# A change to a kernel

A Trainium2 kernel in raw Bass. Each change is traced through the code before it is run; then its result is given, and at the end why.

## The inputs

From the reference program:

~~~python
D_MODEL = 1024
BATCH = 1
SEQ = 512
DEPTH = 2
DEC_BATCH = 8
DEC_SEQ = 8
PAST_LEN = 2048
PAGE_SIZE = 128
N_A = DEPTH // 2
N_B = DEPTH - N_A
MEM_W = D_MODEL // 4
H_MEM = 4
MEM_HD = MEM_W // H_MEM
N_MEM = 256
RET_HD = 128
H_RET = (D_MODEL - MEM_W) // RET_HD
RET_W = H_RET * RET_HD
RET_CHUNK = 128
V_HD = 128
H_MLA = (D_MODEL - MEM_W) // V_HD
MLA_W = H_MLA * V_HD
Q_LORA = 384
KV_LORA = 256
NOPE = 128
ROPE = 64
Q_BLOCK = 128
D_FF = 4 * D_MODEL
ROPE_BASE = 10000.0
EPS = 1e-6
kernel_name = 'yoco_retention_mla_memory_decoder_step'
F32 = jnp.float32
~~~

The reference program's inputs, by name, type and shape:

~~~text
x_prompt: float32 [1, 512, 1024]
x_sample: float32 [8, 8, 1024]
mem_prompt: float32 [1, 256, 1024]
state_ret: float32 [1, 8, 6, 128, 128]
cache_mla: float32 [160, 128, 320]
cache_mem_k: float32 [2, 8, 256, 4, 64]
cache_mem_v: float32 [2, 8, 256, 4, 64]
page_table: int32 [8, 16]
a_norm1: float32 [1, 1024]
a_w_in: float32 [1, 1024, 3328]
a_w_out: float32 [1, 1024, 1024]
b_norm1: float32 [1, 1024]
b_w_in: float32 [1, 1024, 640]
b_q_norm: float32 [1, 384]
b_w_qb: float32 [1, 384, 1152]
b_w_out: float32 [1, 1024, 1024]
kv_norm: float32 [1024]
w_dkv: float32 [1024, 320]
kv_a_norm: float32 [256]
w_uk: float32 [6, 256, 128]
w_uv: float32 [6, 256, 128]
mem_norm: float32 [2, 1024]
w_mem_k: float32 [2, 1024, 256]
w_mem_v: float32 [2, 1024, 256]
mlp_norm: float32 [2, 1024]
w_up: float32 [2, 1024, 4096]
w_down: float32 [2, 4096, 1024]
final_norm: float32 [1024]
~~~

## The kernel

This version passes the check below. Parts that the changes do not touch are left out, as marked.

~~~python
from contextlib import ExitStack
import numpy as np
import concourse.bass as bass
from concourse import mybir
F32 = mybir.dt.float32
F32R = mybir.dt.float32r
I32 = mybir.dt.int32
ALU = mybir.AluOpType
ACT = mybir.ActivationFunctionType
AX = mybir.AxisListType.X
P = 128
D = 1024
KD = D // P
SEQ, NB, TS = 512, 8, 8
NS = NB * TS
ROWS = SEQ + NS
# ... lines 17 to 21 left out
H_MLA, Q_LORA, KV, NOPE, ROPE = 6, 384, 256, 128, 64
CKR = KV + ROPE
# ... lines 24 to 31 left out
TURNS = RT + 1 + H_MLA
MEM_UNITS = 2 * RT
UNITS = MEM_UNITS + RT * H_MLA
CHUNKS = 16
PAIRS = NB // 2
ITEMS = H_MLA + 2 * RT
HT = H_MLA * TS
SLOT = [0] + [(1, 2, 3, 0, 4)[(n - 1) % 5] for n in range(1, CHUNKS)]
GROUP = 8
NGROUP = D_FF // (GROUP * P)
NEW = NS
CHUNK = 512
# ... lines 44 to 67 left out
A_XH = A_RES + ACTS
# ... lines 69 to 74 left out
A_KT = A_WL + NSPLIT * KD * P * 4
A_MROW = A_KT + DEPTH * 2 * NMEM * 4
A_IDENT = A_MROW + DEPTH * 2 * 512 * 4
# ... lines 78 to 80 left out
A_RSTD = A_VEC + 256
A_SS = A_RSTD + TILE
# ... lines 83 to 117 left out
def build(nc, t, o):
    with ExitStack() as ctx:
        def sb(name, shape, dtype, where):
            size = int(np.prod(shape[1:])) * 4
# ... lines 122 to 135 left out
        ident = sb("ident", [P, P], F32, A_IDENT)
# ... lines 137 to 190 left out
        qr = takeB("qr", [P, H_MLA // 2, ROWS])
# ... lines 192 to 197 left out
        qs = takeB("qs", [P, 6, NB, HT])
        ropeCb = sb("ropeCb", [P, ROWS], F32, qs0 + 1024)
        ropeSb = sb("ropeSb", [P, ROWS], F32, qs0 + 1024 + TILE)
        rqs = sb("rqs", [P, NS], F32, A_SS + 4096)
# ... lines 202 to 229 left out
        CH = 8 * CKR * 4
        page_at = [(w, w + CH // 2) for w in (A_XL + 3 * TILE, A_RAW, A_RAW + CH, A_RAW + 2 * CH)] + [(crow_at, A_RSTD + 8192)]
        pages = [[sb(f"pages{n}_{bb}", [P, 4, CKR], F32, page_at[n][bb]) for bb in range(2)] for n in range(5)]
        cTs = [sb(f"cTs{n}", [P, 20, P], F32, A_XH + n * CH) for n in range(2)]
        mE = sb("mE", [P, 2, CHUNK], F32, A_XH + 2 * CH)
        mPT = sb("mPT", [P, 2, CHUNK], F32, A_RSTD)
        sE = sb("sE", [P, 2, CHUNK], F32, A_RSTD + 4096)
# ... lines 237 to 240 left out
        sO = sb("sO", [P, KV], F32, A_KT + 1024)
# ... lines 242 to 244 left out
        ps = ctx.enter_context(nc.psum_tensor("ps", [P, 8, 512], F32))
# ... lines 246 to 253 left out
        dve_own, act_own = sem("dve_own"), sem("act_own")
# ... lines 255 to 275 left out
        r_rows, r_act, r_dve, r_sc, r_masked, r_kv, r_st, r_up, r_state, r_o = (
            sem(f"r_{n}") for n in ("rows", "act", "dve", "sc", "masked", "kv", "st", "up", "state", "o"))
        r_var, r_std, r_norm, r_back, r_mix, r_hi, r_lo = (
            sem(f"r_{n}") for n in ("var", "std", "norm", "back", "mix", "hi", "lo"))
        b_in, uk_in, uk_tr, uk_T = sem("b_in"), sem("uk_in"), sem("uk_tr"), sem("uk_T")
# ... lines 281 to 284 left out
        ab_ps, l_q = sem("ab_ps"), sem("l_q")
        u_half, u_sc, u_max, u_exp, u_norm, u_tr, u_pt, u_pv, u_hi, u_lo = (
            sem(f"u_{n}") for n in ("half", "sc", "max", "exp", "norm", "tr", "pt", "pv", "hi", "lo"))
        pg_in = [[sem(f"pg_in{n}_{bb}") for bb in range(2)] for n in range(5)]
        uv_in, uvs_in, table_in = sem("uv_in"), sem("uvs_in"), sem("table_in")
        l_tr, l_keys_act, l_keys_dve, l_new, l_probs, l_back, l_sc, l_max, l_exp, l_alpha, l_pv, l_o, l_fin = (
            sem(f"l_{n}") for n in ("tr", "keys_act", "keys_dve", "new", "probs", "back", "sc", "max", "exp", "alpha", "pv", "o", "fin"))
# ... lines 292 to 296 left out
        def chunk_step(n):
            return 5 * (n // 4) + 1 + n % 4
        t_order = []
# ... lines 300 to 311 left out
        t_at = {what: x for x, what in enumerate(t_order)}
        def t_done(what):
            kind, n, u = what
            if kind == "keys":
                return (l_keys_dve, n + 1) if u == 3 else (l_keys_act, 4 * n + min(u, 3) + 1)
            return {"new": l_new, "probs": l_probs, "back": l_back}[kind], n + 1
# ... lines 318 to 322 left out
        def _(sp):
# ... lines 324 to 363 left out
            def load_pages(n):
                for bb in range(2):
                    for g in range(4):
                        e = (2 * (n // 4) + bb) * NPAGES + 4 * (n % 4) + g
                        page = sp.value_load(table[0:1, e:e + 1], min_val=0, max_val=t["cache_mla"].shape[0] - 1)
                        sp.dma_start(pages[SLOT[n]][bb][:, g, :],
                                     t["cache_mla"][bass.ds(page, 1), :, :].rearrange("a p n -> p (a n)")).then_inc(pg_in[SLOT[n]][bb], 16)
# ... lines 371 to 384 left out
            for n in range(1, CHUNKS):
                before = [x for x in range(n) if SLOT[x] == SLOT[n]]
                if before:
                    sp.wait_ge(l_pv, chunk_step(before[-1]) + 1)
# ... lines 389 to 392 left out
            sp.wait_ge(l_pv, chunk_step(12) + 1)
# ... lines 394 to 409 left out
        def _(pool):
# ... lines 411 to 416 left out
            def sample_memory(layer):
                m = mem[layer]
                def keys(b):
                    if b >= 4:
                        pool.wait_ge(ms_tr, NB * layer + b - 3)
                    pool.dma_start(m["kc"][:, b % 4], t["cache_mem_k"][layer, b].rearrange("(r p) h d -> p r (h d)", p=P)).then_inc(ms_kc[b % 4], 16)
# ... lines 423 to 469 left out
            pool.wait_ge(l_sc, chunk_step(14) + 1)
# ... lines 471 to 473 left out
        def _(pe):
            mm = pe.matmul
            def dense(m, hi, lo, n=HALF, i=None, ready=None, k=None, part=None, half=None, final=None):
# ... lines 477 to 495 left out
                if final in part:
                    last.then_inc(left_ready if half == 0 else acc_ready, 1)
# ... lines 498 to 520 left out
            def row_scales():
# ... lines 522 to 526 left out
                mm(ps[:, 7, 0:NS], ones[0:NS, :], t1[0:NS, SEQ:ROWS], start=True, stop=True).then_inc(ss_ps, 1)
# ... lines 528 to 549 left out
            def kv_to_rows(m):
# ... lines 551 to 553 left out
                else:
                    pe.wait_ge(ms_kT, NB)
# ... lines 556 to 581 left out
            def sample_keys(layer, b):
                kc = mem[layer]["kc"]
                pe.wait_ge(ms_kc[b % 4], 16 * (2 * layer + b // 4 + 1))
                if b >= 2:
                    pe.wait_ge(ms_kT, NB * layer + b - 1)
# ... lines 587 to 596 left out
            def sample_scores(layer, g):
                G, mb = 2 * layer + g, mem[layer]
                pe.wait_ge(ms_kT, NB * layer + 4 * g + 4)
# ... lines 600 to 629 left out
            def ret_rows(h):
# ... lines 631 to 640 left out
                mm(ps[0:NS, 6, 256:256 + NS], zk[:, SEQ:ROWS], zq[:, SEQ:ROWS], start=True, stop=True).then_inc(r_rows, 1)
# ... lines 642 to 647 left out
            def ret_kv(h):
# ... lines 649 to 653 left out
                for half in range(2):
                    rows = slice(32 * half, 32 * half + 32)
                    mm(ps[rows, 6, 0:P], aTs[:, rows], vrs[:, :], start=True, stop=False)
                for b in range(NB // 2):
                    for half in range(2):
                        rows = slice(32 * half, 32 * half + 32)
                        last = mm(ps[rows, 6, 0:P], qexp[:, 4 * half + b, :], s0[:, 4 * half + b, :], start=False, stop=(b == NB // 2 - 1))
                last.then_inc(r_kv, 1)
            def ret_update(h):
                pe.wait_ge(r_masked, h + 1)
                pe.wait_ge(r_st, h + 1)
                for half in range(2):
                    rows = slice(32 * half, 32 * half + 32)
# ... lines 667 to 675 left out
            def ret_back(h):
# ... lines 677 to 679 left out
                pe.transpose(ps[:, 6, 0:NS], onorm[0:NS, RT, :], ident[0:NS, 0:NS]).then_inc(r_back, 1)
# ... lines 681 to 829 left out
            mm(ps[:, 4, 0:NS], ones[:, :], ss[:, SEQ:ROWS], start=True, stop=True).then_inc(ss_ps, 1)
# ... lines 831 to 857 left out
            def turn(n):
                if n == 0:
                    pe.wait_ge(c_done, 1)
                    pe.wait_ge(ms_kT, 2 * NB)
                if n >= 2:
                    pe.wait_ge(*((c_row, n - 1) if n - 2 <= RT else (uk_T, n - 1 - (RT + 1))))
                bank = 4 + n % 2
                if n <= RT:
                    rows = P if n < RT else NS
                    for c in range(2):
                        pe.transpose(ps[0:rows, bank, P * c:P * c + P], cT[:, c, P * n:P * n + rows], ident[:, :])
                    pe.transpose(ps[0:rows, bank, 2 * P:2 * P + 64], krz[0:64, 0, P * n:P * n + rows], ident[0:64, 0:64]).then_inc(c_tr, 1)
                elif n < TURNS:
                    if n == RT + 1:
                        pe.wait_ge(uk_in, 32)
                    for c in range(2):
                        last = pe.transpose(ps[:, bank, P * c:P * c + P], uk[:, c, n - RT - 1, :], ident[:, :])
# ... lines 875 to 880 left out
            def key_or_value(e):
                if e >= 4:
                    pe.wait_ge((kv_act, kv_dve)[e % 2], (e - 4) // 2 + 1)
                for c in range(2):
                    if e < H_MLA:
                        last = mm(ps[:, e % 4, 0:SEQ], uk[:, c, e, :], cT[:, c, 0:SEQ], start=(c == 0), stop=(c == 1))
                    else:
                        r, half = (e - H_MLA) // 2, (e - H_MLA) % 2
# ... lines 889 to 898 stand in the diff
            pe.wait_ge(ms_lo, 4)
            for c in range(2):
# ... lines 901 to 906 stand in the diff
                if not 0 <= q < MEM_UNITS:
                    return
                if q >= 2:
                    pe.wait_ge(u_exp, q - 1)
                i, b = q // 2, q % 2
                mm(ps[:, q % 2, 0:256], qm[0:64, b, P * i:P * i + P], kT[0:64, 1, b, :], start=True, stop=True).then_inc(u_half, 1)
            def unit_scores(q):
# ... lines 914 to 921 left out
                else:
                    i, h = (q - MEM_UNITS) // H_MLA, (q - MEM_UNITS) % H_MLA
                    keys = P * (i + 1)
                    mm(ps[:, q % 2, 0:keys], qn[:, h, P * i:P * i + P], kn[:, h, 0:keys], start=True, stop=False)
                    last = mm(ps[:, q % 2, 0:keys], qr[:, h // 2, P * i:P * i + P], krz[:, h % 2, 0:keys], start=False, stop=True)
                last.then_inc(u_sc, 1)
            def unit_turn(q):
# ... lines 929 to 933 left out
                if q < MEM_UNITS:
                    for r in range(2):
                        for a in range(2):
                            last = pe.transpose(ps[:, 2, P * (2 * r + a):P * (2 * r + a) + P],
                                                mE[:, q % 2, 256 * a + P * r:256 * a + P * r + P], ident[:, :])
                else:
                    for j in range((q - MEM_UNITS) // H_MLA + 1):
                        last = pe.transpose(ps[:, 2, P * j:P * j + P], mE[:, q % 2, P * j:P * j + P], ident[:, :])
                last.then_inc(u_tr, 1)
            def unit_values(q):
# ... lines 944 to 951 left out
                            h = a + 2 * (q % 2)
                            last = mm(ps[64 * a:64 * a + 64, 3, 0:P], mrow[:, 1, r, MEM_W + 64 * h:MEM_W + 64 * h + 64],
                                      mPT[:, q % 2, 256 * r + P * a:256 * r + P * a + P], start=(r == 0), stop=(r == 1))
                else:
                    i, h = (q - MEM_UNITS) // H_MLA, (q - MEM_UNITS) % H_MLA
# ... lines 957 to 989 stand in the diff
                pair, s = n // 4, 5 * (n // 4)
                pe.wait_ge(l_q, 1)
                if s:
                    pe.wait_ge(l_exp, s)
                for c in range(3):
                    for bb in range(2):
                        kk = cT[:, c, SEQ:ROWS] if c < 2 else krz[:, 0, SEQ:ROWS]
                        last = mm(ps[64 * bb:64 * bb + HT, 6, 0:NEW], qs[:, c, 2 * pair + bb, :], kk, start=(c == 0), stop=(c == 2))
                last.then_inc(l_sc, 1)
            def page_scores(n):
                if not 0 <= n < CHUNKS:
                    return
                s = chunk_step(n)
                pe.wait_ge(l_q, 2)
                pe.wait_ge(l_exp, s)
                pe.wait_ge(l_keys_act, 4 * n + 4)
                pe.wait_ge(l_keys_dve, n + 1)
                for odd in range(2):
                    for c in range(3):
                        for bb in range(2):
                            x = 10 * bb + 2 * (2 * odd + c)
                            last = mm(ps[64 * bb:64 * bb + HT, 6, :].rearrange("p (g o k) -> p o g k", g=2, o=2)[:, odd],
                                      qs[:, 3 * odd + c, 2 * (n // 4) + bb, :], cTs[n % 2][:, x:x + 2, :],
                                      start=(c == 0), stop=(c == 2))
                last.then_inc(l_sc, 1)
            def new_values(n):
                if not (0 <= n < CHUNKS and n % 4 == 0):
# ... lines 1017 to 1021 left out
                for bb in range(2):
                    last = mm(ps[64 * bb:64 * bb + 64, 7, 0:KV], sPT[0:NEW, s % 2, 0, 64 * bb:64 * bb + 64], crow[0:NS, RT, 0:KV],
                              start=True, stop=True)
                last.then_inc(l_pv, 1)
            def page_values(n):
                if not 0 <= n < CHUNKS:
                    return
                s = chunk_step(n)
                pe.wait_ge(l_probs, n + 1)
                pe.wait_ge(l_o, s)
                for g in range(4):
                    for bb in range(2):
# ... lines 1034 to 1051 stand in the diff
                new_values(n - 1)
                turned("keys", n, 4)
                unit_scores(2 * (n + 1))
                if n % 4 == 2 and n > 2:
                    turned("back", n // 4 - 1)
                unit_turn(2 * n)
                turned("probs", n - 1)
# ... lines 1059 to 1061 left out
            dense(M_OUT[1], tiles(mh), tiles(ml), half=0)
            turned("back", PAIRS - 1)
            dense(M_OUT[1] + 1, tiles(mh), tiles(ml), half=0)
            pe.wait_ge(uvs_in, 32)
            pe.wait_ge(l_back, PAIRS)
            pe.wait_ge(l_exp, 5 * PAIRS)
# ... lines 1068 to 1072 left out
            for first, stop in ((0, 2), (2, RT + 1)):
# ... lines 1074 to 1076 left out
                for r in range(first, stop):
                    rows = P if r < RT else NS
                    last = mm(ps[0:rows, 7, 64 * r:64 * r + 64], ss[:, P * r:P * r + rows], ones[:, 0:64], start=True, stop=True)
# ... lines 1080 to 1082 left out
                for n in range(2 * first, 2 * stop):
                    r, g = n // 2, n % 2
                    rows = P if r < RT else NS
                    if n >= 7:
                        pe.wait_ge((y_row_dve, y_row_act)[(n - 7) % 2], (n - 7) // 2 + 1)
                    for j in range(4):
                        last = pe.transpose(ps[0:rows, (n + 4) % 7, P * j:P * j + P], ytmp[:, 4 * g + j, P * r:P * r + rows], ident[:, :])
                    last.then_inc(y_tr, 1)
        @block.scalar
        def _(act):
            own = Count(act_own)
            def do(ins, count=own):
                ins.then_inc(count.sem, 1)
                count.n += 1
                act.wait_ge(count.sem, count.value())
            C = {s: Count(s) for s in (whi_ready, q_free, x_hi, sq_ready, h_hi, std_ready, mem_hi, kv_rows, gate_tanh, me_exp, me_pt,
                                       me_hi, ms_kT, ms_exp, ms_pt, ms_hi, r_act, r_std, r_hi, qa_hi, res_act, memT_taken,
                                       kv_act, u_exp, u_pt, u_hi, l_keys_act, l_new, l_exp, l_alpha, uv_hi, y_ready, y_rms, y_row_act, y_sq)}
            f = act.activation
            def w_head(m, i=None):
# ... lines 1103 to 1106 left out
                do(f(wh[:, m % 2, 0:k, :], raw[:, m % NRAW, 0:k, :], ACT.Copy), C[whi_ready])
# ... lines 1108 to 1117 left out
            def head(dst, src, g, count):
                do(f(dst, src, ACT.Copy, scale=gain[:, g:g + 1]), count)
# ... lines 1120 to 1126 left out
            def x_squares(r):
                act.wait_ge(x_in[r], 16)
                rows, src = (P, xrow[:, r, :]) if r < RT else (NS, xsrow[:, :])
# ... lines 1130 to 1165 left out
            def sample_keys(layer, b):
                act.wait_ge(ms_tr, NB * layer + b + 1)
# ... lines 1168 to 1297 left out
            def out_and_mlp(layer, g_next):
# ... lines 1299 to 1307 left out
                def group(base, i=None):
# ... lines 1309 to 1314 left out
                    for j in range(KD):
                        m = m0 + base + GROUP + j
                        if last and m == M_END - 1:
                            for c in range(2):
# ... lines 1319 to 1323 left out
                                do(f(ytmp[:, j, part], res[:, j, part], ACT.Copy, scale=gain[:, G_FIN + j:G_FIN + j + 1]), C[y_ready])
                        elif last:
# ... lines 1326 to 1329 left out
                            else:
                                do(f(ytmp[:, j, :], res[:, j, :], ACT.Copy, scale=gain[:, G_FIN + j:G_FIN + j + 1]), C[y_ready])
# ... lines 1332 to 1358 left out
            do(f(rqs[:, :], ps[:, 4, 0:NS], ACT.Sqrt, bias=EPS, scale=1.0 / Q_LORA))
            do(f(vec[:, 42:42 + RT], ps[:, 5, 0:64 * RT:64], ACT.Sqrt, bias=EPS, scale=1.0 / Q_LORA), C[std_ready])
            def qb_tile(n):
# ... lines 1362 to 1371 left out
                if j < H_MLA:
                    act.wait_ge(acc_ready, m + 1)
                    do(f(halves(qn[:, j, :]), acc(m), ACT.Copy), C[q_free])
# ... lines 1375 to 1387 left out
            sample_keys(1, 6)
            sample_keys(1, 7)
            qb_tile(5)
            qb_tile(6)
            sample_exp(1, 1)
            qb_tile(7)
# ... lines 1394 to 1402 stand in the diff
                else:
                    r, half = (e - H_MLA) // 2, (e - H_MLA) % 2
                    do(f(vrowB[:, r, 3 * P * half:3 * P * half + 3 * P], ps[:, e % 4, 0:3 * P], ACT.Copy), C[kv_act])
            def unit_exp(q):
                if not 0 <= q < UNITS:
# ... lines 1408 to 1417 left out
                else:
                    i = (q - MEM_UNITS) // H_MLA
                    keys = P * (i + 1)
                    do(f(mE[:, q % 2, 0:keys], ps[:, q % 2, 0:keys], ACT.Exp, bias=vec[:, v + 4:v + 5], scale=vec[:, 48 + i:49 + i],
                         accum_out=vec[:, v + 8:v + 9]), C[u_exp])
            def unit_turn(q):
# ... lines 1424 to 1428 left out
                keys = CHUNK if q < MEM_UNITS else P * ((q - MEM_UNITS) // H_MLA + 1)
                do(f(mPT[:, q % 2, 0:keys], ps[:, 2, 0:keys], ACT.Copy), C[u_pt])
            def unit_values(q):
                if not 0 <= q < UNITS:
                    return
# ... lines 1434 to 1447 stand in the diff
                x, s = t_at["new", n // 4, 0], 5 * (n // 4)
                act.wait_ge(l_tr, x + 1)
                if s >= 2:
                    act.wait_ge(l_pv, s - 1)
                do(f(sPT[0:NEW, s % 2, 0, :], ps[0:NEW, 4 + x % 2, 0:P], ACT.Copy), C[l_new])
            def sample_exp(s):
                act.wait_ge(l_max, s + 1)
                if s >= 2:
                    old = t_at["new", (s - 2) // 5, 0] if (s - 2) % 5 == 0 else t_at["probs", 4 * ((s - 2) // 5) + (s - 2) % 5 - 1, 0]
                    act.wait_ge(l_tr, old + 1)
                    act.wait_ge(l_o, s - 1)
                width = CHUNK if s % 5 else NEW
                do(f(sE[:, s % 2, 0:width], ps[:, 6, 0:width], ACT.Exp, bias=vec[:, 32 + s % 3:33 + s % 3], scale=MLA_SCALE,
                     accum_out=vec[:, 36 + s % 2:37 + s % 2]), C[l_exp])
# ... lines 1462 to 1474 stand in the diff
                unit_values(2 * (n - 1))
                unit_turn(2 * (n - 1) + 1)
                keys(n, 4)
                if 0 <= n < CHUNKS and n % 4 == 0:
                    sample_exp(5 * (n // 4))
                unit_exp(2 * n + 1)
                unit_exp(2 * (n + 1))
            unit_values(UNITS - 1)
            act.wait_ge(l_pv, chunk_step(13) + 1)
# ... lines 1484 to 1486 left out
            do(f(mh[:, 0:H_MLA, SEQ:ROWS], ps[:, 6, 0:H_MLA * NS].rearrange("p (h r) -> p h r", h=H_MLA), ACT.Copy), C[uv_hi])
            out_and_mlp(1, None)
            for first, stop in ((0, 2), (2, RT + 1)):
# ... lines 1490 to 1495 left out
                for r in range(first, stop):
                    rows = P if r < RT else NS
                    act.wait_ge(y_tr, 2 * r + 2)
                    do(f(yrow[r][0:rows, 512:D], ps[0:rows, (2 * r + 5) % 7, :], ACT.Copy, scale=vec[0:rows, 56 + r:57 + r]), C[y_row_act])
                    dst = o["y_p"][0, P * r:P * r + P, 512:D] if r < RT else o["y_s"].rearrange("b t d -> (b t) d")[:, 512:D]
                    act.dma_start(dst, yrow[r][0:rows, 512:D]).then_inc(y_out_act, 16)
        @block.vector
        def _(dve):
            own = Count(dve_own)
            def do(ins, count=own):
                ins.then_inc(count.sem, 1)
                count.n += 1
                dve.wait_ge(count.sem, count.value())
            C = {s: Count(s) for s in (wlo_ready, acc_free, diag_ready, scale_taken, sq_used, mem_lo, x_lo, h_lo,
                                       me_max, me_norm, me_lo, ms_q, ms_max, ms_o, ms_lo, r_dve, r_masked, r_st, r_state, r_var, r_norm, r_mix, r_lo,
                                       c_done, c_row, qa_lo, qr_ready, uk_T, kv_dve, l_q, u_max, u_norm, u_lo,
                                       l_keys_dve, l_probs, l_back, l_max, l_o, l_fin, uv_lo, y_inv, y_row_dve, y_res, y_ss)}
            tt, stt, ts, copy = dve.tensor_tensor, dve.scalar_tensor_tensor, dve.tensor_scalar, dve.tensor_copy
            def w_tail(m, i=None):
                dve.wait_ge(whi_ready, at(m + 1, i))
                k = k_tiles(m)
                do(tt(wl[:, m % 2, 0:k, :], raw[:, m % NRAW, 0:k, :], wh[:, m % 2, 0:k, :].bitcast(F32), ALU.subtract), C[wlo_ready])
            def tail(dst, src, g, hi, count):
                do(stt(dst, src, gain[:, g:g + 1], hi.bitcast(F32), ALU.mult, ALU.subtract), count)
            def add_squares(first, n=ROWS):
                dve.wait_ge(sq_ready, C[sq_used].n + 1)
                if first is None:
                    do(tt(ss[:, 0:n], ss[:, 0:n], sq[:, 0:n], ALU.add), C[sq_used])
# ... lines 1524 to 1530 left out
            def scaled(m, out, r):
                dve.wait_ge(acc_ready, m + 1)
                do(tt(halves(out), acc(m), halves(r), ALU.mult), C[acc_free])
# ... lines 1534 to 1648 left out
            def ret_out(h):
                def rows(n):
# ... lines 1651 to 1664 left out
            def ret_back(h):
                dve.wait_ge(r_back, h + 1)
                turned = ps[:, 5:7, :].rearrange("p a b -> p (a b)")[:, 0:ROWS]
# ... lines 1668 to 1838 left out
            def rotary(m, outs, r, signal, between=None):
                dve.wait_ge(acc_ready, m + 1)
                do(tt(halves(t1[:, :]), acc(m), halves(ropeCb[:, :]), ALU.mult))
                if between is not None and between < M_OUT[1]:
                    w_tail(between)
                for a in range(4):
                    b = 32 * (a ^ 1)
                    do(tt(halves(t2[32 * a:32 * a + 32, :]), acc(m)[b:b + 32], halves(ropeSb[b:b + 32, :]), ALU.mult), C[acc_free] if a == 3 else own)
                if r is None:
                    do(tt(outs, t1[:, :], t2[:, :], ALU.add), signal)
                    return
                do(tt(t1[:, :], t1[:, :], t2[:, :], ALU.add))
                for nth, (out, a, b) in enumerate(outs):
                    do(tt(out, t1[a:b, :], r[a:b, :], ALU.mult), signal if nth == len(outs) - 1 else own)
            dve.wait_ge(b_in, 16 * 4)
            for m in range(M_KV, M_QB):
# ... lines 1855 to 1862 left out
                elif m == M_KV + 2:
                    do(dve.memset(krz[:, :, :], 0.0))
                    rotary(m, ((krz[0:64, 0, :], 0, 64), (krz[64:P, 1, :], 64, P)), rstd[:, :], own)
                elif m < M_BIN + 3:
# ... lines 1867 to 1881 left out
            def qb_tile(n):
                m, j = M_QB + n, QB[n]
                if n == 0:
                    w_tail(m + 1)
                    invert(6, rqs[:, :])
                    rows = vec[:, 42:42 + RT]
                    do(dve.reciprocal(rows, rows))
                    do(ts(vec[:, 48:48 + RT], rows, MLA_SCALE, None, ALU.mult))
                    do(ts(vec[:, 52:52 + RT], rows, -MLA_SCALE, None, ALU.mult))
                if j >= H_MLA:
                    rotary(m, qr[:, j - H_MLA, :], None, C[qr_ready], m + 2)
                elif m + 2 < M_OUT[1]:
# ... lines 1894 to 1902 left out
            sample_norm(1, 0)
            sample_max(1, 1)
            qb_tile(6)
            sample_sum(1, 1)
            sample_low(1, 0)
# ... lines 1908 to 1916 stand in the diff
                    do(copy(crow[0:rows, k, :], ps[0:rows, 4 + k % 2, 0:CKR]), C[c_row])
                elif k < TURNS:
                    dve.wait_ge(uk_tr, k - RT)
                    do(copy(ukT[:, k - RT - 1, :], ps[:, 4 + k % 2, 0:KV]), C[uk_T])
                if k % 2:
                    dve.wait_ge(kv_ps, k + 1)
                    if k < H_MLA:
                        do(copy(kn[:, k, :], ps[:, k % 4, 0:SEQ]), C[kv_dve])
# ... lines 1925 to 1953 stand in the diff
                v = 16 * (q % 2)
                dve.wait_ge(u_sc, q + 1)
                if q < MEM_UNITS:
                    do(dve.reduce_max(vec[:, v:v + 2], ps[:, q % 2, :].rearrange("p (b m) -> p b m", b=2), AX))
                    do(ts(vec[:, v + 4:v + 6], vec[:, v:v + 2], -MEM_SCALE, None, ALU.mult), C[u_max])
                else:
                    i = (q - MEM_UNITS) // H_MLA
                    last = ps[:, q % 2, P * i:P * i + P]
                    do(tt(last, last, diag[:, :], ALU.add))
                    do(dve.reduce_max(vec[:, v:v + 1], ps[:, q % 2, 0:P * (i + 1)], AX))
                    do(ts(vec[:, v + 4:v + 5], vec[:, v:v + 1], vec[:, 52 + i:53 + i], None, ALU.mult), C[u_max])
            def unit_norm(q):
# ... lines 1966 to 1969 left out
                if q < MEM_UNITS:
                    do(dve.reciprocal(vec[:, v + 12:v + 14], vec[:, v + 8:v + 10]))
                    E = mE[:, q % 2, :].rearrange("p (b m) -> p b m", b=2)
                    do(tt(E, E, vec[:, v + 12:v + 14].unsqueeze(2).to_broadcast([P, 2, NMEM]), ALU.mult), C[u_norm])
# ... lines 1974 to 1977 left out
            def unit_values(q):
# ... lines 1979 to 1982 left out
                do(tt(ml[:, h, P * i:P * i + P], ps[:, 3, 0:P], mh[:, h, P * i:P * i + P].bitcast(F32), ALU.subtract), C[u_lo])
            def keys(n, u):
                if not 0 <= n < CHUNKS:
                    return
                x = t_at["keys", n, u]
                dve.wait_ge(l_tr, x + 1)
                if n >= 2:
                    dve.wait_ge(l_sc, chunk_step(n - 2) + 1)
                do(copy(cTs[n % 2][:, 4 * u:4 * u + 4, :], ps[:, 4 + x % 2, :].rearrange("p (g k) -> p g k", g=4)), C[l_keys_dve])
            def probs(n):
                if not 0 <= n < CHUNKS:
                    return
                x, s = t_at["probs", n, 0], chunk_step(n)
                dve.wait_ge(l_tr, x + 1)
# ... lines 1997 to 1999 left out
            def back(n):
                x = t_at["back", n, 0]
                dve.wait_ge(l_tr, x + 1)
                dve.wait_ge(u_pv, MEM_UNITS)
                for bb in range(2):
                    b = 2 * n + bb
                    do(copy(ols[:, :, :, TS * b:TS * b + TS],
                            ps[:, 4 + x % 2, 0:2 * P].rearrange("p (c x) -> p c x", c=2)[:, :, 64 * bb:64 * bb + H_MLA * TS].rearrange("p c (h t) -> p c h t", t=TS)),
                       C[l_back] if bb else own)
            def sample_max(s):
                dve.wait_ge(l_sc, s + 1)
                width = CHUNK if s % 5 else NEW
                if s % 5 == 0:
                    do(tt(ps[:, 6, 0:NEW], ps[:, 6, 0:NEW], newmask[:, s // 5, :], ALU.add))
# ... lines 2014 to 2018 left out
            def sample_update(s):
# ... lines 2020 to 2026 left out
                    alpha = vec[:, 38 + s % 2:39 + s % 2]
                    do(stt(vec[:, 40:41], vec[:, 40:41], alpha, total, ALU.mult, ALU.add))
                    do(stt(sA[:, :], sA[:, :], alpha, ps[:, 7, 0:KV], ALU.mult, ALU.add), C[l_o])
                if s % 5 == 4:
                    do(dve.reciprocal(vec[:, 41:42], vec[:, 40:41]))
# ... lines 2032 to 2037 stand in the diff
                if 0 <= n - 2 < CHUNKS and (n - 2) % 4 == 0:
                    sample_update(5 * ((n - 2) // 4))
                unit_norm(2 * (n - 1) + 1)
                unit_norm(2 * n)
                unit_values(2 * (n - 2) + 1)
                if 0 <= n - 1 < CHUNKS:
# ... lines 2044 to 2057 stand in the diff
            sample_update(chunk_step(CHUNKS - 1))
            w_tail(M_OUT[1] + 1)
            back(PAIRS - 1)
            dve.wait_ge(uv_hi, 1)
            do(tt(ml[:, 0:H_MLA, SEQ:ROWS], ps[:, 6, 0:H_MLA * NS].rearrange("p (h r) -> p h r", h=H_MLA),
                  mh[:, 0:H_MLA, SEQ:ROWS].bitcast(F32), ALU.subtract), C[uv_lo])
            out_and_mlp(1, None)
            for first, stop in ((0, 2), (2, RT + 1)):
# ... lines 2066 to 2070 left out
                for r in range(first, stop):
                    rows = P if r < RT else NS
                    dve.wait_ge(y_tr, 2 * r + 1)
                    do(ts(yrow[r][0:rows, 0:512], ps[0:rows, (2 * r + 4) % 7, :], vec[0:rows, 56 + r:57 + r], None, ALU.mult), C[y_row_dve])
def constants():
    f = np.float32
    def rope_tables(half, heads):
        pos = np.concatenate([np.arange(SEQ), np.tile(PAST + np.arange(TS), NB)]).astype(f)
        inv = (f(10000.0) ** (-np.arange(half, dtype=f) / f(half))).astype(f)
        ang = (pos[None, :] * inv[:, None]).astype(f)
        cos, sin = np.cos(ang).astype(f), np.sin(ang).astype(f)
        return np.tile(np.concatenate([cos, cos]), (heads, 1)), np.tile(np.concatenate([sin, -sin]), (heads, 1))
# ... lines 2083 to 2091 left out
    same = (r[:, None] // TS == r[None, :] // TS) & (r[None, :] >= r[:, None])
    c["c_maskS"] = np.where(same[None], g ** np.maximum(r[None, None, :] - r[None, :, None], 0) * RET_SCALE, 0.0).transpose(1, 0, 2).astype(f)
    qdec = np.concatenate([np.array(DECAY)[:, None] ** (i[None] + 1.0), np.array(DECAY)[:, None] ** (r[None] % TS + 1.0)], 1)
    c["c_qdec"] = np.broadcast_to(qdec[None], (P,) + qdec.shape).astype(f)
    kd = np.array(DECAY)[None, :] ** (P - 1.0 - i[:, None]) * RET_SCALE
    kds = np.array(DECAY)[None, :] ** (TS - 1.0 - (i[:, None] % TS)) * RET_SCALE
    c["c_kdec"] = np.concatenate([kd, kds], 1).astype(f)
    c["c_blkq"] = np.broadcast_to((r[None, 0:NS // 2] // TS == np.arange(NB // 2)[:, None])[None], (P, NB // 2, NS // 2)).astype(f)
    c["c_blkv"] = (r[:, None] // TS % (NB // 2) == np.arange(NB // 2)[None, :]).astype(f)
    c["c_diag"] = np.where(j[None, :] <= i[:, None], 0.0, -1e30).astype(f)
    row = np.arange(P)
    nm = np.zeros((P, 4, NEW), f)
    for pair in range(4):
        b = 2 * pair + row // 64
        ok = (r[None, :] // TS == b[:, None]) & (r[None, :] % TS <= row[:, None] % TS)
# ... lines 2107 to 2111 left out
_OUTS = [("y_p", (1, SEQ, D)), ("y_s", (NB, TS, D)), ("ret_p", (1, 1, H_RET, P, P)), ("ckr_p", (1, SEQ, CKR)),
         ("mem_k", (DEPTH, 1, NMEM, H_MEM, MEM_HD)), ("mem_v", (DEPTH, 1, NMEM, H_MEM, MEM_HD)),
         ("ret_s", (1, NB, H_RET, P, P)), ("ckr_s", (NB, TS, CKR))]
def kernel(**inputs):
# ... lines 2116 to 2123 left out
    t = {n: nc.dram_tensor(f"in_{n}", a.shape, mybir.dt.from_np(a.dtype), kind="ExternalInput").ap() for n, a in arrays.items()}
    o = {n: nc.dram_tensor(f"out_{n}", shape, F32, kind="ExternalOutput").ap() for n, shape in _OUTS}
# ... lines 2126 to 2128 left out
~~~

## The check

Each version is built for the chip and then run in the instruction-level simulator with its race detector on. The run must end, and the outputs must be finite and agree with the reference within bounds. A version can fail by a data race, a semaphore race, a deadlock, NaN or inf, wrong values, a read of memory that it has not written, or a refusal by the build. The simulator fills memory that was never written with NaN and refuses most reads of bytes that still belong to an earlier tile.

## Change 1, to the kernel above

~~~diff
--- before.py
+++ after.py
@@ -889,10 +889,41 @@
                         last = mm(ps[:, e % 4, 0:3 * P], cT[:, c, P * r:P * r + P],
                                   uv[:, c, 3 * half:3 * half + 3, :].rearrange("p h v -> p (h v)"), start=(c == 0), stop=(c == 1))
                 last.then_inc(kv_ps, 1)
+            def turned(kind, n, u=0):
+                if (kind, n, u) not in t_at:
+                    return
+                x = t_at[kind, n, u]
+                if x >= 2:
+                    pe.wait_ge(*t_done(t_order[x - 2]))
+                bank = 4 + x % 2
+                if kind == "keys":
+                    if u in (0, 2):
+                        pe.wait_ge(pg_in[SLOT[n]][u // 2], 64 * SLOT[:n + 1].count(SLOT[n]))
+                    for g in range(4):
+                        bb, k, two = (4 * u + g) // 10, (4 * u + g) % 10 // 2, g % 2
+                        rows = pages[SLOT[n]][bb][:, 2 * two:2 * two + 2, :].rearrange("p g n -> p (g n)")
+                        last = pe.transpose(ps[:, bank, P * g:P * g + P], rows[:, P * k:P * k + P], ident[:, :])
+                elif kind == "probs":
+                    s = chunk_step(n)
+                    pe.wait_ge(l_exp, s + 1)
+                    for g in range(4):
+                        last = pe.transpose(ps[:, bank, P * g:P * g + P], sE[:, s % 2, P * g:P * g + P], ident[:, :])
+                elif kind == "new":
+                    pe.wait_ge(l_exp, 5 * n + 1)
+                    last = pe.transpose(ps[0:NEW, bank, 0:P], sE[:, n % 2, 0:NEW], ident[:, :])
+                else:
+                    pe.wait_ge(l_fin, n + 1)
+                    for c in range(2):
+                        last = pe.transpose(ps[:, bank, P * c:P * c + P], sO[:, P * c:P * c + P], ident[:, :])
+                last.then_inc(l_tr, 1)
             for k in range(ITEMS):
                 if k < TURNS:
                     turn(k)
                 key_or_value(k)
+                if k >= TURNS:
+                    if k == TURNS:
+                        pe.wait_ge(uk_T, H_MLA)
+                    turned("keys", 0, k - TURNS)
                 if k == 1:
                     sample_back(1, 1)
             pe.wait_ge(uk_T, H_MLA)
@@ -901,6 +932,7 @@
                 for h in range(H_MLA):
                     last = mm(ps[:, 6 + c, NS * h:NS * h + NS], ukT[:, h, P * c:P * c + P], qn[:, h, SEQ:ROWS], start=True, stop=True)
             last.then_inc(ab_ps, 1)
+            turned("keys", 0, 3)
             pe.wait_ge(kv_act, ITEMS // 2)
             pe.wait_ge(kv_dve, ITEMS // 2)
             def unit_half(q):
@@ -957,33 +989,6 @@
                     for j in range(i + 1):
                         last = mm(ps[:, 3, 0:P], vrowB[:, j, P * h:P * h + P], mPT[:, q % 2, P * j:P * j + P], start=(j == 0), stop=(j == i))
                 last.then_inc(u_pv, 1)
-            def turned(kind, n, u=0):
-                if (kind, n, u) not in t_at:
-                    return
-                x = t_at[kind, n, u]
-                if x >= 2:
-                    pe.wait_ge(*t_done(t_order[x - 2]))
-                bank = 4 + x % 2
-                if kind == "keys":
-                    if u in (0, 2):
-                        pe.wait_ge(pg_in[SLOT[n]][u // 2], 64 * SLOT[:n + 1].count(SLOT[n]))
-                    for g in range(4):
-                        bb, k, two = (4 * u + g) // 10, (4 * u + g) % 10 // 2, g % 2
-                        rows = pages[SLOT[n]][bb][:, 2 * two:2 * two + 2, :].rearrange("p g n -> p (g n)")
-                        last = pe.transpose(ps[:, bank, P * g:P * g + P], rows[:, P * k:P * k + P], ident[:, :])
-                elif kind == "probs":
-                    s = chunk_step(n)
-                    pe.wait_ge(l_exp, s + 1)
-                    for g in range(4):
-                        last = pe.transpose(ps[:, bank, P * g:P * g + P], sE[:, s % 2, P * g:P * g + P], ident[:, :])
-                elif kind == "new":
-                    pe.wait_ge(l_exp, 5 * n + 1)
-                    last = pe.transpose(ps[0:NEW, bank, 0:P], sE[:, n % 2, 0:NEW], ident[:, :])
-                else:
-                    pe.wait_ge(l_fin, n + 1)
-                    for c in range(2):
-                        last = pe.transpose(ps[:, bank, P * c:P * c + P], sO[:, P * c:P * c + P], ident[:, :])
-                last.then_inc(l_tr, 1)
             def new_scores(n):
                 if not (0 <= n < CHUNKS and n % 4 == 0):
                     return
@@ -1034,18 +1039,21 @@
                         last = mm(ps[64 * bb:64 * bb + 64, 7, 0:KV], sPT[:, s % 2, g, 64 * bb:64 * bb + 64], pages[SLOT[n]][bb][:, g, 0:KV],
                                   start=(g == 0), stop=(g == 3))
                 last.then_inc(l_pv, 1)
+            def next_keys(n, u):
+                if n > 0:
+                    turned("keys", n, u)
             for n in range(-1, CHUNKS + 2):
-                turned("keys", n, 0)
+                next_keys(n, 0)
                 page_scores(n - 1)
-                turned("keys", n, 1)
-                turned("keys", n, 2)
+                next_keys(n, 1)
+                next_keys(n, 2)
                 page_values(n - 2)
                 unit_values(2 * (n - 1))
                 if n % 4 == 1:
                     turned("new", n // 4)
                 unit_turn(2 * (n - 1) + 1)
                 unit_half(2 * n + 1)
-                turned("keys", n, 3)
+                next_keys(n, 3)
                 unit_scores(2 * n + 1)
                 new_scores(n)
                 unit_half(2 * (n + 1))
@@ -1394,9 +1402,19 @@
             sample_heads(1, 0)
             sample_turn(1, 1)
             qb_tile(8)
+            def keys(n, u):
+                if not 0 <= n < CHUNKS:
+                    return
+                x = t_at["keys", n, u]
+                act.wait_ge(l_tr, x + 1)
+                if n >= 2:
+                    act.wait_ge(l_sc, chunk_step(n - 2) + 1)
+                do(f(cTs[n % 2][:, 4 * u:4 * u + 4, :], ps[:, 4 + x % 2, :].rearrange("p (g k) -> p g k", g=4), ACT.Copy), C[l_keys_act])
             for e in range(0, ITEMS, 2):
                 if e == 2:
                     sample_heads(1, 1)
+                if e == 12:
+                    keys(0, 0)
                 act.wait_ge(kv_ps, e + 1)
                 if e < H_MLA:
                     do(f(kn[:, e, :], ps[:, e % 4, 0:SEQ], ACT.Copy), C[kv_act])
@@ -1434,14 +1452,6 @@
                 act.wait_ge(u_pv, q + 1)
                 i, h = unit_place(q)
                 do(f(mh[:, h, P * i:P * i + P], ps[:, 3, 0:P], ACT.Copy), C[u_hi])
-            def keys(n, u):
-                if not 0 <= n < CHUNKS:
-                    return
-                x = t_at["keys", n, u]
-                act.wait_ge(l_tr, x + 1)
-                if n >= 2:
-                    act.wait_ge(l_sc, chunk_step(n - 2) + 1)
-                do(f(cTs[n % 2][:, 4 * u:4 * u + 4, :], ps[:, 4 + x % 2, :].rearrange("p (g k) -> p g k", g=4), ACT.Copy), C[l_keys_act])
             def new_probs(n):
                 if not (0 <= n < CHUNKS and n % 4 == 0):
                     return
@@ -1462,13 +1472,18 @@
                 if s % 5:
                     do(f(vec[:, 38 + s % 2:39 + s % 2], vec[:, 32 + (s - 1) % 3:33 + (s - 1) % 3], ACT.Exp,
                          bias=vec[:, 32 + s % 3:33 + s % 3], scale=-1.0), C[l_alpha])
+            def next_keys(n, u):
+                if n > 0:
+                    keys(n, u)
+            keys(0, 1)
+            keys(0, 2)
             act.wait_ge(out_dma, 16 * 2 * DEPTH)
             for n in range(-1, CHUNKS + 1):
-                keys(n, 0)
+                next_keys(n, 0)
                 unit_values(2 * (n - 2) + 1)
                 unit_turn(2 * (n - 1))
-                keys(n, 1)
-                keys(n, 2)
+                next_keys(n, 1)
+                next_keys(n, 2)
                 new_probs(n - 1)
                 if 0 <= n - 1 < CHUNKS:
                     sample_exp(chunk_step(n - 1))
@@ -1908,9 +1923,24 @@
             qb_tile(7)
             qb_tile(8)
             sample_norm(1, 1)
+            def norms(rows, heads):
+                size = rows.stop - rows.start
+                return rqs[rows, :].rearrange("p (b t) -> p b t", t=TS).unsqueeze(1).to_broadcast([size, heads, NB, TS])
+            def rope_queries(half, which):
+                for a in range(2):
+                    do(tt(qs[64 * half:64 * half + 64, which, :, :].rearrange("p b (j a t) -> p a j b t", a=2, t=TS)[:, a],
+                          qr[64 * a:64 * a + 64, :, SEQ:ROWS].rearrange("p j (b t) -> p j b t", t=TS),
+                          norms(slice(64 * a, 64 * a + 64), H_MLA // 2), ALU.mult))
             for k in range(ITEMS):
                 if k == 3:
                     sample_low(1, 1)
+                if k == 6:
+                    do(dve.memset(qs[64:P, 2, :, :], 0.0))
+                    do(dve.memset(qs[0:64, 3, :, :], 0.0))
+                if k == 8:
+                    rope_queries(0, 2)
+                if k == 10:
+                    rope_queries(1, 5)
                 if k <= RT:
                     rows = P if k < RT else NS
                     dve.wait_ge(c_tr, k + 1)
@@ -1925,29 +1955,10 @@
                     else:
                         r, half = (k - H_MLA) // 2, (k - H_MLA) % 2
                         do(copy(vrowB[:, r, 3 * P * half:3 * P * half + 3 * P], ps[:, k % 4, 0:3 * P]), C[kv_dve])
-            do(dve.memset(qs[64:P, 2, :, :], 0.0))
-            do(dve.memset(qs[0:64, 3, :, :], 0.0))
-            def norms(rows, heads):
-                size = rows.stop - rows.start
-                return rqs[rows, :].rearrange("p (b t) -> p b t", t=TS).unsqueeze(1).to_broadcast([size, heads, NB, TS])
-            def rope_queries(half, which):
-                for a in range(2):
-                    do(tt(qs[64 * half:64 * half + 64, which, :, :].rearrange("p b (j a t) -> p a j b t", a=2, t=TS)[:, a],
-                          qr[64 * a:64 * a + 64, :, SEQ:ROWS].rearrange("p j (b t) -> p j b t", t=TS),
-                          norms(slice(64 * a, 64 * a + 64), H_MLA // 2), ALU.mult))
             def latent_queries(half, which, c, count=own):
                 rows, src = (slice(0, P), slice(0, P)) if half is None else (slice(64 * half[0], 64 * half[0] + 64), slice(64 * half[1], 64 * half[1] + 64))
                 do(tt(qs[rows, which, :, :].rearrange("p b (h t) -> p h b t", t=TS),
                       ps[src, 6 + c, 0:H_MLA * NS].rearrange("p (h b t) -> p h b t", h=H_MLA, t=TS), norms(src, H_MLA), ALU.mult), count)
-            rope_queries(0, 2)
-            rope_queries(1, 5)
-            dve.wait_ge(ab_ps, 1)
-            latent_queries(None, 0, 0)
-            latent_queries(None, 1, 1, C[l_q])
-            latent_queries((1, 0), 3, 0)
-            latent_queries((0, 1), 4, 0)
-            latent_queries((1, 0), 4, 1)
-            latent_queries((0, 1), 5, 1, C[l_q])
             def unit_max(q):
                 if not 0 <= q < UNITS:
                     return
@@ -2032,6 +2043,15 @@
                     if s >= 5:
                         dve.wait_ge(l_tr, t_at["back", s // 5 - 1, 0] + 1)
                     do(ts(sO[:, :], sA[:, :], vec[:, 41:42], None, ALU.mult), C[l_fin])
+            dve.wait_ge(ab_ps, 1)
+            latent_queries(None, 0, 0)
+            latent_queries(None, 1, 1, C[l_q])
+            unit_max(0)
+            keys(0, 3)
+            latent_queries((1, 0), 3, 0)
+            latent_queries((0, 1), 4, 0)
+            latent_queries((1, 0), 4, 1)
+            latent_queries((0, 1), 5, 1, C[l_q])
             dve.wait_ge(out_dma, 16 * 2 * DEPTH)
             for n in range(-1, CHUNKS + 1):
                 probs(n - 2)
@@ -2044,14 +2064,16 @@
                     sample_max(chunk_step(n - 1))
                 if 0 <= n - 2 < CHUNKS:
                     sample_update(chunk_step(n - 2))
-                keys(n, 3)
+                if n > 0:
+                    keys(n, 3)
                 unit_values(2 * (n - 1))
                 if 0 <= n < CHUNKS and n % 4 == 0:
                     sample_max(5 * (n // 4))
                 unit_max(2 * n + 1)
                 if n % 4 == 2 and n > 2:
                     back(n // 4 - 1)
-                unit_max(2 * (n + 1))
+                if n >= 0:
+                    unit_max(2 * (n + 1))
             probs(CHUNKS - 1)
             unit_values(UNITS - 1)
             w_tail(M_OUT[1])
~~~

### Trace

1. Hunks in order.
 - PE: `turned` is defined earlier. `turned("keys", 0, 0..2)` is issued at k = 11, 12, 13 and `turned("keys", 0, 3)` after `ab_ps`. These touch banks 4/5, `l_tr` and `pg_in`.
 - PE: the old `turned` is deleted. `next_keys` skips u = 0..3 for n = 0.
 - ACT: `keys` moves up. `keys(0,0)` runs at e == 12, and `keys(0,1)` and `keys(0,2)` run before the `out_dma` wait. They write `cTs[0]` and `l_keys_act`.
 - DVE: the `qs` memsets go to k == 6 and `rope_queries` to k == 8 and 10.
 - DVE: the `ab_ps` wait and the latent queries move down. `unit_max(0)` and `keys(0,3)` stand between the first `l_q` increment and the remaining four reads of banks 6/7.
 - DVE: the loop skips `keys(0,3)` and `unit_max(0)`.

2. Counts: RT = 4, TURNS = 11, ITEMS = 14, MEM_UNITS = 8. At k = 11, 12, 13 the argument `k - TURNS` is 0, 1, 2. Lines 300 to 311, which build `t_order`, are left out. The old PE loop issued keys 0, 1, 2, 3 of chunk 0 first, and the new order is the same, so x = 0, 1, 2, 3 and the banks are 4, 5, 4, 5.

3. Are banks 4/5 free at k = 11? `turn(9)` used bank 5 and `turn(10)` bank 4. DVE drains them with `C[uk_T]`, and `pe.wait_ge(uk_T, H_MLA)` waits for all six, which also lie behind the `c_row` copies in DVE order. The wait covers both banks.

4. Can the early transposes deadlock?
 - At k = 13, x = 2 waits `l_keys_act >= 1`. ACT runs `keys(0,0)` at e == 12 before its `kv_ps` wait, and needs only `l_tr >= 1` from k = 11.
 - `key_or_value(12)` needs `kv_act >= 5`, which is e = 8. `key_or_value(13)` needs `kv_dve >= 5`, which is k = 9. Both come earlier.
 - x = 3 needs `l_keys_act >= 2`. ACT reaches `keys(0,1)` after e = 12, whose `kv_ps >= 13` is already issued. No cycle forms here.
 - `pg_in[0][0]` must reach 64. The SP lines that issue `load_pages(0)` are left out, so their guard cannot be traced.

5. Counts later: chunk 0 gives `l_keys_act` u = 0, 1, 2, 4, so 4, as `page_scores` wants. `l_keys_dve` gets one increment from `keys(0,3)`. The DVE guards `n > 0` and `n >= 0` each drop exactly one old call, so nothing is doubled.

6. What do the early writes overwrite?
 - `cTs[0]` covers A_XH to A_XH + 10240. ACT writes after `l_tr >= 1`, behind the earlier PE work in PE order, since matmuls complete in order. Other aliases are in omitted lines.
 - The `qs` memsets cover bytes 3072 to 6144 of qs, where `ropeCb` (1024 to 3328) and `ropeSb` (3328 to 5632) lie. Their last printed reader is DVE's `rotary` in `qb_tile(6)`, and `do` waits for its completion. It precedes k == 6.
 - `rope_queries` reads `qr` and `rqs`, both finished by DVE before the loop.

7. Does `unit_max(0)` block? It waits `u_sc >= 1`. PE gives that in n = -1 at `unit_scores(0)`, a memory unit that by the printed lines needs no second `l_q`. `keys(0,3)` waits `l_tr >= 4`, which PE issues earlier. DVE goes on.

8. Who may overwrite bank 6 while the latent queries read it? The readers are `latent_queries((1, 0), 3, 0)`, reading `ps[0:64, 6, 0:384]`, and `latent_queries((0, 1), 4, 0)`, reading `ps[64:128, 6, 0:384]`. Both come after the first `C[l_q]`. The writer is `new_scores(0)`: `mm(ps[64 * bb:64 * bb + HT, 6, 0:NEW], ...)` with start=True, on partitions 0..47 and 64..111, columns 0..63. Its waits are `pe.wait_ge(l_q, 1)` and, only if s is nonzero, `l_exp`; here s = 0. So its own wait permits it before these reads.

9. What ordered them before the change? PE in n = 0 had to issue `turned("keys", 0, 2)` before `new_scores(0)`, and that waited `l_keys_act >= 1`. ACT produced it in n = 0, behind `unit_exp(0)` in n = -1, whose bias is `vec[:, v + 4...]` from `unit_max(0)`. DVE ran `unit_max(0)` after all six latent queries, so the chain latent reads, u_max, u_exp, l_keys_act, PE closed the gap.

10. Does anything replace the chain? Trace PE after `ab_ps`.
 - It runs `turned("keys", 0, 3)` (needs ACT's keys(0,1)), `kv_act` 7 and `kv_dve` 7 (all from before the latent queries), and then n = -1 with `unit_half(0)` and `unit_scores(0)`.
 - In n = 0, `next_keys` does nothing, and `page_scores(-1)`, `page_values(-2)`, `unit_values(-2)` and `unit_turn(-1)` are out of range. Then come `unit_half(1)` (no wait since q < 2), `unit_scores(1)` and `new_scores(0)`.
 - Some wait lines of `unit_scores` are left out. Even a wait on `u_max` or `u_exp` of unit 0 would now prove only `unit_max(0)`, which stands before the four late latent queries. `turned("keys", 0, 4)`, `unit_turn(0)` and `page_scores(0)` with `l_q` 2 all come after `new_scores(0)`.

11. Timing: after `u_sc` 1, DVE still has a 512-column reduce, a small scale, a 512-column copy in `keys(0,3)` and then the four reads. PE has about two short units before `new_scores(0)`. The write can land before or during the bank 6 reads. The Trainium skill's PSUM page says that TensorE writing while VectorE reads one bank and quadrant is a collision, and that engines need a semaphore between them. None is present. If PE wins, the absorbed queries for which = 3 and 4 would also read scores in columns 0..63.

12. Bank 7: `new_values(0)` follows the new probabilities, which need `sample_exp(0)` and DVE's `sample_max(0)`, after all the latent queries. That bank stays ordered.

13. Weighing: the early key transposes and the moved `qs` work close on the printed lines. The unordered pair in bank 6 stands: DVE's third and fourth latent queries against PE's `new_scores(0)`, released by `l_q` 1 alone. Wrong values would follow from the same fault, but the race detector should meet it first. The forecast is a data race on PSUM bank 6.

Verdict before the run: it fails with a data race (chance of passing: 7 in 100).

### Result

The version failed with a data race.

~~~text
PsumBankConflict: PSUM bank conflict (core 0): DVE READ(ps) and the earlier PE WRITE(ps) both use PSUM bank 6, partitions 0-31, and nothing orders them: the earlier instruction is PE instruction #6106 and engine DVE is only synchronized with PE instructions through #6099.
Prior Instruction I-7698 :  PE Matmult out=[dt.float32@ps_set+3072:[[4096, 48], [1, 64]]] in=[dt.float32@krz_97_set+512:[[1152, 128], [1, 64]], dt.float32@qs_104_set+768:[[2304, 128], [1, 48]]] start_tensor_calc=False stop_tensor_calc=True tile_size=(128, 64) tile_position=(0, 0) 
Current Instruction I-15470 : DVE TensorTensor wait:S[l_keys_dve]>=1 out=[dt.float32@qs_104_set+148608:[[2304, 64], [8, 6], [48, 8], [1, 8]]] in=[dt.float32@ps_set+3072:[[4096, 64], [1, 384]], dt.float32@rqs_107_set:[[64, 64], [0, 6], [1, 64]]] op=AluOpType.mult  update:S[dve_own]++1
~~~

## Trying a fix

Step 8 found this fault. PE #6106 is the stop=True matmul of `new_scores(0)`, `bb` 0, reading `qs` offset 768. DVE's `latent_queries((1, 0), 3, 0)` reads bank 6 unordered, synchronized only through #6099. The write must await the second `l_q`, which keeps DVE's new order.

~~~diff
--- before.py
+++ after.py
@@ -994,5 +994,5 @@
                     return
                 pair, s = n // 4, 5 * (n // 4)
-                pe.wait_ge(l_q, 1)
+                pe.wait_ge(l_q, 2)
                 if s:
                     pe.wait_ge(l_exp, s)
~~~

The second `l_q` increment follows all four late latent queries, so both quadrant pairs of bank 6 are free before `new_scores(0)`. No cycle forms on the printed lines: `unit_max(0)` needs `unit_scores(0)` and `keys(0, 3)` needs `l_tr` 4, both issued earlier by PE. `l_q` ends at 2, so later pairs pass the wait. The remaining risk is a later fault in aliases set in left-out lines. Chance of passing: 90 in 100.

The patched version passed the check.

The run confirms that `pe.wait_ge(l_q, 2)` removes the conflict and ends without deadlock; the patched version was not run on a chip. The patch cures the fault. It gives up the overlap of `new_scores(0)` with the late latent queries, including the last two, which read only bank 7. The rest of the change stays, though its hunks were not tested alone. A separate count raised after `latent_queries((0, 1), 4, 0)` would order the bank 6 accesses without waiting for the two bank 7 reads; that form was not run.

## Why change 1 failed

The rule comes from the Trainium skill's PSUM page: two engines on one bank and quadrant need a semaphore between them. On a chip that page measures an overlap as an error with wrong reads, so a chip run is exposed to harm. Before the change, the printed lines order the same early wait only through the chain by way of `unit_max(0)`, which followed all six latent queries. The wait of `unit_exp(0)` on that maximum is itself in a left-out line; step 9 infers it from the bias operand.

The trace in hindsight. Steps 8 to 10 decided it, and they hold. Steps 8 and 13 named the pair of accesses in the message. The "about two short units" of step 11 is an estimate of timing that no run measured. Step 4 left the guard of `load_pages(0)` open, and step 6 left the other aliases of `cTs[0]` open, because those lines are left out. The patched version keeps the early transposes, the moved memsets and the early `cTs[0]` writes and passes, which settles those doubts for the check only.

To carry over. When work is moved ahead of the rest of a group of PSUM readers, check each wait on an early count of that group's semaphore, and find which unrelated chain had really been holding the next writer of the bank back.
